# A change to a kernel

A Trainium2 kernel in Tile for eight cores. Each change is traced through the code before it is run; then its result is given, and at the end why.

## The inputs

From the reference program:

~~~python
D_MODEL = 1024
BATCH = 1
SEQ = 1024
DEPTH = 1
ATT_HEADS = 8
HEAD_DIM = 64
ATT_WIDTH = ATT_HEADS * HEAD_DIM
CONV_GROUPS = 8
CONV_WIDTH = D_MODEL - ATT_WIDTH
CONV_K = 3
FFN_CONV_K = 3
D_FF = 2816
Q_BLOCK = 128
RMS_EPS = 1e-6
IN_COLS = 3 * ATT_WIDTH + 3 * CONV_WIDTH + 2 * D_MODEL
IN_SPLITS = (ATT_WIDTH, 2 * ATT_WIDTH, 3 * ATT_WIDTH,
             3 * ATT_WIDTH + CONV_WIDTH, 3 * ATT_WIDTH + 2 * CONV_WIDTH,
             3 * ATT_WIDTH + 3 * CONV_WIDTH, 3 * ATT_WIDTH + 3 * CONV_WIDTH + D_MODEL)
kernel_name = "hybrid_stickbreak_shortconv_convffn"
_drawn_inputs = setup_float32
def setup_float32(seed: int = 0) -> dict:
    key = jax.random.key(0)
    ks = jax.random.split(key, 14)
    f32 = jnp.float32
    def nrm(k, shape, fan_in):
        return jax.random.normal(k, shape, f32) * (fan_in ** -0.5)
    def gain(k):
        return 1.0 + 0.05 * jax.random.normal(k, (DEPTH, D_MODEL), f32)
    return {
        "x": jax.random.normal(ks[0], (BATCH, SEQ, D_MODEL), f32),
        "norm_mix_pre": gain(ks[1]),
        "w_in": nrm(ks[2], (DEPTH, D_MODEL, IN_COLS), D_MODEL),
        "conv_mix_w": nrm(ks[3], (DEPTH, CONV_K, CONV_WIDTH), CONV_K),
        "w_att_branch": nrm(ks[4], (DEPTH, ATT_WIDTH, D_MODEL), ATT_WIDTH),
        "w_conv_branch": nrm(ks[5], (DEPTH, CONV_WIDTH, D_MODEL), CONV_WIDTH),
        "w_out": nrm(ks[6], (DEPTH, D_MODEL, D_MODEL), D_MODEL),
        "norm_mix_post": gain(ks[7]),
        "norm_ffn_pre": gain(ks[8]),
        "w_up": nrm(ks[9], (DEPTH, D_MODEL, 2 * D_FF), D_MODEL),
        "conv_ffn_w": nrm(ks[10], (DEPTH, FFN_CONV_K, 2 * D_FF), FFN_CONV_K),
        "w_down": nrm(ks[11], (DEPTH, D_FF, D_MODEL), D_FF),
        "norm_ffn_post": gain(ks[12]),
    }
def setup_float32(seed=0):
    import zlib
    import numpy as np
    out = dict(_drawn_inputs(seed))
    spreads = {}
    factors = {}
    for name, (base, spread) in spreads.items():
        noise = np.random.default_rng([zlib.crc32(name.encode()), seed]).standard_normal(out[name].shape)
        drawn = base * np.exp(spread * noise) if base else spread * noise
        out[name] = __import__('jax').numpy.asarray(drawn.astype(out[name].dtype))
    for name, factor in factors.items():
        out[name] = (out[name] * factor).astype(out[name].dtype)
    return out
def setup_inputs():
    return {k: jnp.asarray(v).astype(jnp.bfloat16) for k, v in setup_float32(0).items()}
~~~

## The kernel

This version passes the check below.

~~~python
import numpy as np
import concourse.bass as bass
from concourse import mybir
from concourse import masks
from concourse.libnrt import PhysicalAddress, get_dma_mask_from_physical, logical_to_physical_core_id
from concourse.replica_groups import get_hbm_peer
dt = mybir.dt
BF = dt.bfloat16
F32 = dt.float32
AF = mybir.ActivationFunctionType
ALU = mybir.AluOpType
ENG = mybir.EngineType
GROUPS = [list(range(8))]
EPS = 1e-6
NB = 66
def input_shard_spec():
    return {"conv_mix_w": (None, None, ("core_a", "core_b", "hbm")), "w_down": (None, "hbm", None)}
def overlap(ap2d, col0, n, stride, width):
    part = list(ap2d.ap)[0]
    return bass.AP(ap2d.tensor, ap2d.offset + col0, [list(part), [stride, n], [1, width]])
def kernel(tc, ins, outs):
    with tc.manual_schedule(engines={ENG.Pool, ENG.SP}):
        body(tc, ins, outs)
def body(tc, ins, outs):
    nc = tc.nc
    x, w_in, w_up, w_down = ins["x"], ins["w_in"], ins["w_up"], ins["w_down"]
    out = outs[0]
    V, S, T, G = nc.vector, nc.scalar, nc.tensor, nc.gpsimd
    pid = nc.sync.partition_id()
    maskdram = nc.inline_tensor(
        np.array([[0.0] * 2 + [1.0] * 2] + [[1.0] * 4] * 7, dtype=np.float32), name="halo_mask")
    def after(later, earlier):
        tc.add_manual_dep(
            later.ins, earlier.ins.name,
            mybir.DependencyInfo(mybir.DependencyClass.Sync, mybir.DependencyReason.DATA),
            reason="pace the weight stream")
    loads = []
    def wload(o, i, lag=4):
        d = nc.sync.dma_start(out=o, in_=i)
        if len(loads) >= lag:
            after(d, loads[-lag])
        loads.append(d)
        return d
    with tc.sbuf_pool(name="keep", bufs=1) as keep, tc.sbuf_pool(name="big", bufs=1) as big, \
            tc.psum_pool(name="ps", bufs=1) as ps:
        def bank(tag, bufs, dtype=F32, cols=512):
            return ps.tile([128, cols], dtype, tag=tag, bufs=bufs, name=tag)
        mm = lambda dtype=F32, cols=512: bank("mm", 2, dtype, cols)
        cur = [0]
        def at(off, shape, dtype, name):
            n = int(np.prod(shape[1:])) * (4 if dtype == F32 else 2)
            cur[0] = off + (n + 31) // 32 * 32
            return big.tile(shape, dtype, name=name, offset=off)
        nxt = lambda shape, dtype, name: at(cur[0], shape, dtype, name)
        R0, R1, R2 = 0, 16384, 32768
        hall = [at(R0 + 8192 * h, [128, 8, 8, 64], BF, f"hall{h}") for h in range(2)]
        cur[0] = R1
        wT = [nxt([128, 8, 128], BF, f"wT{i}") for i in range(5)]
        xo = nxt([128, 1024], BF, "xo")
        xn = nxt([128, 1024], BF, "xn")
        hmine = nxt([128, 2, 8, 64], BF, "hmine")
        cur[0] = R2
        wac = nxt([128, 8, 1024], BF, "wac")
        wo = nxt([128, 8, 1024], BF, "wo")
        wu = [nxt([128, 2, 8, 256 if j < 5 else 128], BF, f"wu{j}") for j in range(6)]
        wd = [nxt([128, 1024], BF, f"wd{j}") for j in range(11)]
        R4 = cur[0]
        qz = nxt([128, 1024], BF, "qz")
        kz = nxt([128, 1024], BF, "kz")
        vcb = nxt([128, 1024], BF, "vcb")
        vtok = nxt([128, 8, 128], BF, "vtok")
        cv = nxt([128, 1024], BF, "cv")
        ut = nxt([128, 1026], BF, "ut")
        es = [nxt([128, 512], F32, f"e{i}") for i in range(3)]
        sps = [nxt([128, 512], BF, f"sp{i}") for i in range(3)]
        ws = [nxt([128, 512], BF, f"w{i}") for i in range(3)]
        tss = [nxt([128, 512], BF, f"ts{i}") for i in range(2)]
        ident = keep.tile([128, 128], BF, name="ident")
        onesm = keep.tile([128, 128], BF, name="onesm")
        pairm = keep.tile([128, 128], F32, name="pairm")
        vecs = keep.tile([128, 160], F32, name="vecs")
        epsc = keep.tile([128, 1], F32, name="epsc")
        xT = keep.tile([128, 2, 8, NB], BF, name="xT")
        x1T = keep.tile([128, 2, 8, NB], BF, name="x1T")
        h2 = [keep.tile([128, 2, 8, NB], BF, name=f"h2_{h}") for h in range(2)]
        frecv = [keep.tile([128, 512], BF, name=f"frecv{h}") for h in range(2)]
        sg = keep.tile([128, 2, 8, NB], F32, name="sg")
        x1tok = [keep.tile([128, 512], BF, name=f"x1tok{h}") for h in range(2)]
        g_fpost = keep.tile([128, 512], BF, name="g_fpost")
        oc = keep.tile([128, 1026], BF, name="oc")
        gs = keep.tile([128, 2, 1026], BF, name="gs")
        ocin = [keep.tile([128, 8, NB], BF, name=f"ocin{h}") for h in range(2)]
        gsin = [keep.tile([128, 2, 8, NB], BF, name=f"gsin{h}") for h in range(2)]
        ntri = keep.tile([128, 128], BF, name="ntri")
        nones = keep.tile([128, 128], BF, name="nones")
        m01 = keep.tile([128, 128], BF, name="m01")
        mneg = keep.tile([128, 128], BF, name="mneg")
        s1 = keep.tile([90, 128], BF, name="s1")
        s3 = keep.tile([3, 128], BF, name="s3")
        cmix = keep.tile([128, 3], F32, name="cmix")
        hm4 = keep.tile([4, 1], F32, name="hm4")
        xh = keep.tile([4, 1024], BF, name="xh")
        ssq = keep.tile([128, 2], F32, name="ssq")
        rstd = keep.tile([128, 1], F32, name="rstd")
        s0 = keep.tile([8, 128], BF, name="s0")
        g_pre = keep.tile([128, 8], F32, name="g_pre")
        g_post = vecs[:, 8:16]
        g_ffn = vecs[:, 16:24]
        def cw(i, c):
            o = 24 + 33 * (c // 11) + 11 * i + c % 11
            return vecs[:, o:o + 1]
        apid = S.partition_id()
        nc.sync.dma_start(out=xo[0:64, :], in_=x[0, bass.ds(pid * 64, 64), :])
        S.dma_start(out=xo[64:128, :], in_=x[0, bass.ds(apid * 64 + 512, 64), :])
        S.preload_act_table_set("natural_log_exp_and_others")
        V.memset(s3[:], 0.0)
        V.memset(s1[:], 0.0)
        g8 = lambda nm: ins[nm][0].rearrange("(a b) -> a b", b=128)
        nc.sync.dma_start(out=s0[:], in_=g8("norm_mix_pre"))
        def win(t, half, c0, n):
            src = w_in[0].rearrange("(k p) c -> p k c", p=128)
            return wload(wT[t][:, :, half: half + n], src[:, :, bass.ds(c0, n)], lag=6)
        win(0, 0, pid * 64, 64)
        win(0, 64, pid * 64 + 512, 64)
        win(1, 0, pid * 64 + 1024, 64)
        win(1, 64, pid * 64 + 1536, 64)
        pb = pid % 2
        with tc.collective(replica_groups=GROUPS, shared_outs=[hall[0][:], hall[1][:]], sems=2, stream="h") as cc:
            masks.make_identity(nc, ident[:])
            V.memset(epsc[:], EPS)
            V.memset(onesm[:], 1.0 / 1024)
            masks.make_lower_triangular(nc, ntri[:], val=-1.0, diag=True)
            G.memset(nones[:], -1.0)
            G.memset(m01[:], 1.0)
            G.affine_select(out=m01[:], in_=m01[:], pattern=[[1, 128]], compare_op=ALU.is_gt,
                            fill=0.0, base=0, channel_multiplier=-1)
            G.memset(mneg[:], 0.0)
            G.affine_select(out=mneg[:], in_=mneg[:], pattern=[[1, 128]], compare_op=ALU.is_gt,
                            fill=-1e30, base=0, channel_multiplier=-1)
            V.memset(oc[:, 0:2], 0.0)
            V.memset(ut[:, 0:2], 0.0)
            V.memset(qz[64:128, :], 0.0)
            V.memset(kz[64:128, :], 0.0)
            V.memset(vtok[:, :, 64:128], 0.0)
            V.memset(gs[:, :, 0:2], 0.0)
            pv0 = bank("av", 2, BF, 1024)
            T.transpose(pv0[:, 0:8], s0[:], ident[0:8, 0:8])
            V.tensor_copy(g_pre[:], pv0[:, 0:8])
            S.activation(xn[:, 0:512], xo[:, 0:512], AF.Square, accum_out=ssq[:, 0:1])
            V.scalar_tensor_tensor(xn[:, 512:1024], xo[:, 512:1024], 1.0, xo[:, 512:1024], op0=ALU.mult, op1=ALU.mult,
                                   accum_out=ssq[:, 1:2])
            V.tensor_tensor(rstd[:], ssq[:, 0:1], ssq[:, 1:2], op=ALU.add)
            S.activation(rstd[:], rstd[:], AF.Ln, bias=epsc[:], scale=1.0 / 1024)
            S.activation(rstd[:], rstd[:], AF.Exp, scale=-0.5)
            V.tensor_scalar(xn[:], xo[:], rstd[:], None, op0=ALU.mult)
            pt = [mm(BF, 512) for h in range(2)]
            for h in range(2):
                for k in range(8):
                    T.transpose(pt[h][:, k * 64:(k + 1) * 64], xn[64 * h:64 * h + 64, k * 128:(k + 1) * 128],
                                ident[64 * h:64 * h + 64, 64 * h:64 * h + 64])
                hm = V.tensor_tensor(hmine[:, h], pt[h][:].rearrange("p (k t) -> p k t", t=64),
                                     g_pre[:].unsqueeze(2).to_broadcast([128, 8, 64]), op=ALU.mult)
            for h in range(2):
                inc = cc.remote_dma_broadcast_einops(
                    hall[h][:].rearrange("p r k t -> p r (k t)"), hmine[:, h].rearrange("p k t -> p (k t)"),
                    remote_sem=cc.sems[h], repeat="R p f -> S p R f")
            for h in range(2):
                cc.wait_inc(cc.sems[h], inc, acquire=[hall[h][:]])
        scratch = bank("av", 2)
        for _ in range(8):
            T.matmul(scratch[:], hmine[:, 0, 0:2, :].rearrange("p a b -> p (a b)"),
                     hmine[:, 0].rearrange("p a b -> p (a b)"), start=True, stop=True)
        nc.sync.dma_start(out=xh[0:2, :], in_=x[0, bass.ds((pid * 64 + 1022) % 1024, 2), :])
        nc.sync.dma_start(out=xh[2:4, :], in_=x[0, bass.ds(pid * 64 + 510, 2), :])
        nc.sync.dma_start(out=hm4[:], in_=maskdram[bass.ds(pid, 1), :].rearrange("a b -> b a"))
        def small_vectors():
            pv = mm(BF, 1024)
            T.transpose(pv[:, 0:90], s1[:], ident[0:90, 0:90])
            T.transpose(pv[:, 156:159], s3[:], ident[0:3, 0:3])
            d = V.tensor_copy(vecs[:, 0:90], pv[:, 0:90])
            tc.add_manual_dep(d.ins, hm.ins.name, mybir.DependencyInfo(
                mybir.DependencyClass.NoSync, mybir.DependencyReason.DATA), reason="behind the first norm")
            V.tensor_copy(cmix[:], pv[:, 156:159])
        d = win(2, 0, pid * 64 + 2048, 64)
        after(d, hm)
        win(2, 64, pid * 64 + 2560, 64)
        win(3, 0, pid * 128 + 3072, 128)
        win(4, 0, pid * 128 + 4096, 128)
        nc.sync.dma_start(out=s1[8:16, :], in_=g8("norm_mix_post"))
        nc.sync.dma_start(out=s1[16:24, :], in_=g8("norm_ffn_pre"))
        nc.sync.dma_start(out=s3[:, 64:128], in_=ins["conv_mix_w"][0, :, :])
        cfw = ins["conv_ffn_w"][0].rearrange("i (c b) -> i c b", b=128)
        for part in range(2):
            for i in range(3):
                c0 = 24 + 33 * part + 11 * i
                nc.sync.dma_start(out=s1[c0:c0 + 11, :], in_=cfw[i, bass.ds(pb * 11 + 22 * part, 11), :])
        for r in range(0, 8, 2):
            wload(wac[0:64, r:r + 2, :], ins["w_att_branch"][0].rearrange("(r c) n -> c r n", c=64)[:, r:r + 2, :])
            wload(wac[64:128, r:r + 2, :], ins["w_conv_branch"][0].rearrange("(r c) n -> c r n", c=64)[:, r:r + 2, :])
        for b in range(2):
            wload(g_fpost[64 * b:64 * b + 64, :],
                  ins["norm_ffn_post"][0:1, 512 * b:512 * b + 512].to_broadcast([64, 512]))
        for k in range(8):
            wload(wo[:, k, :], ins["w_out"][0].rearrange("(k p) n -> p k n", p=128)[:, k, :])
        upv = w_up[0].rearrange("(k p) c -> p k c", p=128)
        for j in range(6):
            n = 256 if j < 5 else 128
            for part in range(2):
                for kk in range(0, 8, 4):
                    wload(wu[j][:, part, kk:kk + 4], upv[:, kk:kk + 4, bass.ds(pb * 1408 + 2816 * part + 256 * j, n)])
        for j in range(11):
            wload(wd[j][:], w_down[0, 128 * j:128 * (j + 1), :])
        def proj(t, h):
            p = mm()
            for k in range(8):
                T.matmul(p[:].rearrange("p (r t) -> p r t", t=64), wT[t][:, k, :], hall[h][:, :, k, :],
                         start=(k == 0), stop=(k == 7))
            return p
        cnt = {"e": 0, "sp": 0, "w": 0, "ts": 0}
        def rot(lst, key):
            cnt[key] += 1
            return lst[(cnt[key] - 1) % len(lst)]
        def gates(h):
            for gi in range(2):
                p = proj(3 + gi, h)
                V.tensor_scalar(gs[:, gi, 2 + 512 * h: 514 + 512 * h], p[:], -80.0, None, op0=ALU.max)
        def exchange_gates(h):
            with tc.collective(replica_groups=GROUPS, shared_outs=[gsin[h][:]], sems=1, stream=f"g{h}") as cc:
                inc = 0
                for gi in range(2):
                    inc += cc.remote_dma_broadcast_einops(
                        gsin[h][:, gi], overlap(gs[:, gi], 512 * h, 8, 64, NB),
                        remote_sem=cc.sems[0], rearrange="R p S f -> S p R f")
                cc.wait_inc(cc.sems[0], inc, acquire=[gsin[h][:]])
        def exchange_heads(h):
            with tc.collective(replica_groups=GROUPS, shared_outs=[ocin[h][:]], sems=1, stream=f"o{h}") as cc:
                inc = cc.remote_dma_broadcast_einops(
                    ocin[h][:], overlap(oc[:], 512 * h, 8, 64, NB),
                    remote_sem=cc.sems[0], rearrange="R p S f -> S p R f")
                cc.wait_inc(cc.sems[0], inc, acquire=[ocin[h][:]])
        L, H = slice(0, 64), slice(64, 128)
        def qkv(h):
            t0 = 512 * h
            c = slice(t0, t0 + 512)
            p = proj(0, h)
            S.mul(qz[L, c], p[L, :], 0.125)
            V.tensor_copy(kz[L, c], p[H, :])
            p = proj(1, h)
            V.tensor_copy(vcb[:, c], p[:])
            pvt = mm(BF, 512)
            for j in range(4):
                T.transpose(pvt[:, j * 64:(j + 1) * 64], vcb[L, t0 + 128 * j: t0 + 128 * (j + 1)], ident[0:64, 0:64])
            V.tensor_copy(vtok[:, 4 * h:4 * h + 4, 0:64], pvt[:, 0:256].rearrange("p (j d) -> p j d", d=64))
        def attention(h):
            t0 = 512 * h
            top = 4 * h + 3
            av = bank("av", 2)
            prev = None
            for i in range(top, -1, -1):
                c0 = max(0, 128 * (i - 4 * h))
                diag = i >= 4 * h
                n = 512 - c0
                cs = slice(c0, 512)
                ki = kz[:, 128 * i:128 * (i + 1)]
                qi = qz[:, t0 + c0: t0 + 512]
                z = bank("z", 2)
                T.matmul(z[:, cs], ki, qi, start=True, stop=True)
                e = rot(es, "e")
                S.activation(e[:, cs], z[:, cs], AF.Exp)
                S.activation(e[:, cs], e[:, cs], AF.Ln, bias=1.0)
                sp = rot(sps, "sp")
                V.scalar_tensor_tensor(sp[:, cs], e[:, cs], 40.0, z[:, cs], op0=ALU.min, op1=ALU.max)
                if diag:
                    V.tensor_tensor(sp[:, c0:c0 + 128], sp[:, c0:c0 + 128], m01[:], op=ALU.mult)
                P = bank("P", 2)
                T.matmul(P[:, cs], ki, qi, start=True, stop=False)
                if diag:
                    T.matmul(P[:, c0:c0 + 128], ident[:], mneg[:], start=False, stop=False)
                if prev is not None:
                    pc = max(0, 128 * (i + 1 - 4 * h))
                    T.matmul(P[:, pc:512], nones[:], prev[:, pc:512], start=False, stop=False)
                T.matmul(P[:, cs], ntri[:], sp[:, cs], start=False, stop=True)
                w = rot(ws, "w")
                S.activation(w[:, cs], P[:, cs], AF.Exp)
                vi = vtok[:, i, :]
                if diag:
                    T.matmul(av[:, c0:c0 + 128], vi, w[:, c0:c0 + 128], start=(i == top), stop=False)
                    if n > 128:
                        T.matmul(av[:, c0 + 128:512], vi, w[:, c0 + 128:512], start=False, stop=(i == 0))
                else:
                    T.matmul(av[:], vi, w[:], start=False, stop=(i == 0))
                if i > 0:
                    if prev is None:
                        prev = sp
                    else:
                        nt = rot(tss, "ts")
                        pc = max(0, 128 * (i + 1 - 4 * h))
                        V.tensor_tensor(nt[:, pc:512], prev[:, pc:512], sp[:, pc:512], op=ALU.add)
                        if pc > c0:
                            V.tensor_copy(nt[:, c0:pc], sp[:, c0:pc])
                        prev = nt
            V.tensor_copy(oc[0:64, 2 + t0:2 + t0 + 512], av[0:64, :])
        def conv(h):
            t0 = 512 * h
            p = proj(2, h)
            c = cv[H, t0:t0 + 512]
            V.tensor_copy(c, p[0:64, :])
            V.tensor_tensor(ut[H, 2 + t0:514 + t0], p[H, :], c, op=ALU.mult)
            V.tensor_scalar(c, ut[H, t0:t0 + 512], cmix[H, 0:1], None, op0=ALU.mult)
            V.scalar_tensor_tensor(c, ut[H, t0 + 1:t0 + 513], cmix[H, 1:2], c, op0=ALU.mult, op1=ALU.add)
            V.scalar_tensor_tensor(c, ut[H, t0 + 2:t0 + 514], cmix[H, 2:3], c, op0=ALU.mult, op1=ALU.add)
            V.tensor_tensor(oc[H, 2 + t0:514 + t0], c, vcb[H, t0:t0 + 512], op=ALU.mult)
        def residual():
            V.tensor_scalar(xh[:], xh[:], hm4[:], None, op0=ALU.mult)
            pr = mm(BF, 1024)
            for k in range(8):
                T.transpose(pr[:, k * 128:(k + 1) * 128], xo[:, k * 128:(k + 1) * 128], ident[:])
            V.tensor_copy(xT[:, :, :, 2:NB], pr[:].rearrange("p (k h t) -> p h k t", h=2, t=64))
            pr2 = mm(BF, 1024)
            for k in range(8):
                T.transpose(pr2[:, k * 4:(k + 1) * 4], xh[:, k * 128:(k + 1) * 128], ident[0:4, 0:4])
            V.tensor_copy(xT[:, :, :, 0:2], pr2[:, 0:32].rearrange("p (k h t) -> p h k t", h=2, t=2))
        def newton_rsqrt(ms, n):
            v, y, t = [keep.tile([128, NB], F32, name=f"rs{i}", tag=f"rs{i}", bufs=1)[:, 0:n] for i in range(3)]
            V.tensor_scalar(v, ms, EPS, None, op0=ALU.add)
            V.tensor_scalar(y.bitcast(dt.int32), v.bitcast(dt.int32), -0.5, 1597463007.0, op0=ALU.mult, op1=ALU.add)
            for _ in range(3):
                V.scalar_tensor_tensor(t, v, -0.5, y, op0=ALU.mult, op1=ALU.mult)
                V.tensor_tensor(t, t, y, op=ALU.mult)
                V.scalar_tensor_tensor(y, t, 1.5, y, op0=ALU.add, op1=ALU.mult)
            return y
        def rsqrt(ms, n, scale=1.0):
            r = keep.tile([128, NB], F32, name="r", tag="r", bufs=4)[:, 0:n]
            S.activation(r, ms, AF.Ln, bias=epsc[:], scale=scale)
            S.activation(r, r, AF.Exp, scale=-0.5)
            return r
        def sigmoid(h):
            S.activation(sg[:], gsin[h][:], AF.Exp, scale=-1.0)
            S.activation(sg[:], sg[:], AF.Ln, bias=1.0)
            S.activation(gsin[h][:], sg[:], AF.Exp, scale=-1.0)
        def mid(h):
            mg = keep.tile([128, 8, NB], BF, name=f"mg{h}")
            for b in range(2):
                ya, yc = bank("z", 2), bank("P", 2)
                for c in range(4):
                    ct = 4 * b + c
                    for r in range(8):
                        T.matmul(ya[:, c * NB:(c + 1) * NB], wac[0:64, r, ct * 128:(ct + 1) * 128], ocin[h][0:64, r, :],
                                 start=(r == 0), stop=(r == 7))
                        T.matmul(yc[:, c * NB:(c + 1) * NB], wac[64:128, r, ct * 128:(ct + 1) * 128], ocin[h][64:128, r, :],
                                 start=(r == 0), stop=(r == 7))
                v3 = lambda p: p[:, 0:4 * NB].rearrange("p (c t) -> p c t", t=NB)
                t1 = keep.tile([128, 4, NB], BF, name="t1", tag="t1", bufs=2)
                t2 = keep.tile([128, 4, NB], BF, name="t2", tag="t2", bufs=2)
                for gi, (t, y) in enumerate(((t1, ya), (t2, yc))):
                    V.tensor_tensor(t[:], v3(y), gsin[h][:, gi, 4 * b:4 * b + 4, :], op=ALU.mult)
                V.tensor_tensor(mg[:, 4 * b:4 * b + 4, :], t1[:], t2[:], op=ALU.add)
            ms = bank("av", 2)
            m2 = [bank("z", 2), bank("P", 2)]
            for kb in range(2):
                for b in range(2):
                    for c in range(4):
                        ct = 4 * b + c
                        for k in range(4 * kb, 4 * kb + 4):
                            T.matmul(m2[b][:, c * NB:(c + 1) * NB], wo[:, k, ct * 128:(ct + 1) * 128], mg[:, k, :],
                                     start=(k == 0 and c == 0), stop=(k == 7 and c == 3))
            m2g = keep.tile([128, 8, NB], F32, name="m2g", tag="m2g", bufs=1)
            for b in range(2):
                sq = keep.tile([128, 4 * NB], BF, name="sq", tag="sq", bufs=2)
                S.activation(sq[:], m2[b][:, 0:4 * NB], AF.Square)
                V.tensor_tensor(m2g[:, 4 * b:4 * b + 4, :], m2[b][:, 0:4 * NB].rearrange("p (c t) -> p c t", t=NB),
                                g_post[:, 4 * b:4 * b + 4].unsqueeze(2).to_broadcast([128, 4, NB]), op=ALU.mult)
                for c in range(4):
                    T.matmul(ms[:, 0:NB], onesm[:], sq[:, c * NB:(c + 1) * NB],
                             start=(b == 0 and c == 0), stop=(b == 1 and c == 3))
            r1 = rsqrt(ms[:, 0:NB], NB)
            ms2 = bank("av", 2)
            x1h = x1T[:, h]
            for b in range(2):
                a = keep.tile([128, 4, NB], BF, name="aa", tag="aa", bufs=2)
                cs = slice(4 * b, 4 * b + 4)
                V.tensor_tensor(a[:], m2g[:, cs, :], r1.unsqueeze(1).to_broadcast([128, 4, NB]), op=ALU.mult)
                V.tensor_tensor(x1h[:, cs, :], a[:], xT[:, h, cs, :], op=ALU.add)
                sq = keep.tile([128, 4, NB], BF, name="sq", tag="sq", bufs=2)
                S.activation(sq[:], x1h[:, cs, :], AF.Square)
                for c in range(4):
                    T.matmul(ms2[:, 0:NB], onesm[:], sq[:, c, :],
                             start=(b == 0 and c == 0), stop=(b == 1 and c == 3))
            r2 = rsqrt(ms2[:, 0:NB], NB)
            hg = keep.tile([128, 8, NB], BF, name="hg", tag="hg", bufs=1)
            V.tensor_tensor(hg[:], x1h, g_ffn.unsqueeze(2).to_broadcast([128, 8, NB]), op=ALU.mult)
            V.tensor_tensor(h2[h][:, 0], hg[:], r2.unsqueeze(1).to_broadcast([128, 8, NB]), op=ALU.mult)
        def to_pair(dst, src, name):
            with tc.collective(replica_groups=GROUPS, shared_outs=[dst], sems=1, stream=name) as cc:
                for arm in tc.SwitchCoreId([ENG.Pool], n=128):
                    peer = get_hbm_peer(arm.pa)
                    cc.remote_dma(dst, src, remote_sem=cc.sems[0], pid=peer.peer_pid,
                                  routing_id=peer.peer_routing_id, dma_engine_mask=peer.peer_dma_mask)
                cc.wait_inc(cc.sems[0], 16, acquire=[dst], expected_ns=1500)
        qkv(0)
        attention(0)
        qkv(1)
        small_vectors()
        attention(1)
        conv(0)
        exchange_heads(0)
        gates(0)
        exchange_gates(0)
        conv(1)
        gates(1)
        exchange_gates(1)
        exchange_heads(1)
        sigmoid(0)
        sigmoid(1)
        V.tensor_tensor(pairm[:, 0:64], ident[:, 0:64], ident[:, 64:128], op=ALU.add)
        V.tensor_scalar(pairm[:, 64:128], pairm[:, 0:64], 1.0 / 1024, None, op0=ALU.mult)
        V.tensor_copy(pairm[:, 0:64], pairm[:, 64:128])
        residual()
        mid(0)
        to_pair(h2[0][:, 1], h2[0][:, 0], "h2a")
        mid(1)
        to_pair(h2[1][:, 1], h2[1][:, 0], "h2b")
        tc.keep_in_program_order(S.preload_act_table_set("gelu_apprx_tanh_and_others"))
        cur[0] = R4
        pT = [nxt([128, 11, 2, 64], BF, f"pT{h}") for h in range(2)]
        t0s = [nxt([128, 2, 64], F32, f"t0_{i}") for i in range(8)]
        gls = [nxt([128, 2, 64], BF, f"gl{i}") for i in range(4)]
        yos = [nxt([128, 512], BF, f"yo{h}") for h in range(2)]
        yts = [nxt([128, 512], BF, f"yt{h}") for h in range(2)]
        fsend = [nxt([128, 512], BF, f"fsend{h}") for h in range(2)]
        fj = nxt([128, 512], BF, "fj")
        yall = [at(R0 + 8192 * h, [128, 8, 512], BF, f"yall{h}") for h in range(2)]
        tags = [("mm", 2), ("z", 2), ("P", 2)]
        c2 = {"u": 0, "t": 0, "g": 0}
        def up(j, h):
            tag, bufs = tags[c2["u"] % 3]
            c2["u"] += 1
            p = bank(tag, bufs)
            ts = []
            for part in (1, 0):
                u = p[:, part * 2 * NB: (part + 1) * 2 * NB].rearrange("p (s t) -> p s t", t=NB)
                for k in range(8):
                    T.matmul(u, wu[j // 2][:, part, k, (j % 2) * 128:(j % 2) * 128 + 128],
                             h2[h][:, :, k, :], start=(k == 0), stop=(k == 7))
            for part in (1, 0):
                ct = 11 * part + j
                u = p[:, part * 2 * NB: (part + 1) * 2 * NB].rearrange("p (s t) -> p s t", t=NB)
                t0 = t0s[c2["t"] % 8][:]
                c2["t"] += 1
                S.activation(t0, u[:, :, 0:64], AF.Copy, scale=cw(0, ct))
                V.scalar_tensor_tensor(t0, u[:, :, 1:65], cw(1, ct), t0, op0=ALU.mult, op1=ALU.add)
                V.scalar_tensor_tensor(t0, u[:, :, 2:66], cw(2, ct), t0, op0=ALU.mult, op1=ALU.add)
                ts.append(t0)
            gl = gls[c2["g"] % 4][:]
            c2["g"] += 1
            S.activation(gl, ts[0], AF.Gelu_apprx_tanh)
            (V if h == 0 else G).tensor_tensor(pT[h][:, j], gl, ts[1], op=ALU.mult)
        def tokens(h):
            px = mm(BF, 512)
            for k in range(8):
                b = k // 4
                T.transpose(px[64 * b:64 * b + 64, 128 * (k % 4):128 * (k % 4) + 128], x1T[:, h, k, 2:NB], ident[:])
            V.tensor_copy(x1tok[h][:], px[:])
        def down(h):
            fp, f = bank("av", 2), bank("av", 2)
            for slot, acc in ((1, fp), (0, f)):
                for j in range(11):
                    for b in range(2):
                        T.matmul(acc[64 * b:64 * b + 64, :], pT[h][:, j, slot], wd[j][:, 512 * b:512 * (b + 1)],
                                 start=(j == 0), stop=(j == 10 and slot == 1))
                if slot == 1:
                    S.copy(fsend[h][:, 0:256], fp[:, 0:256])
                    V.tensor_copy(fsend[h][:, 256:512], fp[:, 256:512])
                    to_pair(frecv[h][:], fsend[h][:], f"f{h}")
            T.matmul(f[:], ident[:], frecv[h][:], start=False, stop=True)
            fs = keep.tile([128, 1], F32, name=f"fs{h}")
            S.activation(fj[:], f[:], AF.Square, accum_out=fs[:])
            pm = mm()
            T.matmul(pm[:, 0:1], pairm[:], fs[:], start=True, stop=True)
            fr = rsqrt(pm[:, 0:1], 1) if h == 1 else newton_rsqrt(pm[:, 0:1], 1)
            V.scalar_tensor_tensor(yts[h][:], f[:], fr, g_fpost[:], op0=ALU.mult, op1=ALU.mult)
            V.tensor_tensor(yos[h][:], yts[h][:], x1tok[h][:], op=ALU.add)
        for h in range(2):
            V.memset(yall[h][:], 0.0)
        def send(h):
            with tc.collective(replica_groups=GROUPS, shared_outs=[yall[h][:]], sems=1, stream=f"y{h}") as cc:
                for arm in tc.SwitchCoreId([ENG.Pool], n=128):
                    r = arm.logical % 8
                    dst = logical_to_physical_core_id(arm.logical - r, arm.node_id_4)
                    pa = PhysicalAddress.from_phys(dst, node_id=arm.node_id_4)
                    cc.remote_dma(yall[h][:, r, :], yos[h][:], remote_sem=cc.sems[0], pid=pa.pnc, routing_id=pa.rid,
                                  dma_engine_mask=get_dma_mask_from_physical(int(arm), dst))
                    if r == 0:
                        base = arm.logical
                        n = sum(get_dma_mask_from_physical(
                            logical_to_physical_core_id(base + q, arm.node_id_4), dst).bit_count() for q in range(8))
                        cc.wait_inc(cc.sems[0], n, acquire=[yall[h][:]], expected_ns=1500)
            for b in range(2):
                o = out[0, 512 * h:512 * (h + 1), 512 * b:512 * (b + 1)].rearrange("(r t) c -> t r c", t=64)
                (nc.sync if b == 0 else nc.scalar).dma_start(out=o, in_=yall[h][64 * b:64 * b + 64, :, :])
        for h in range(2):
            for j in range(11):
                up(j, h)
            if h == 1:
                tc.keep_in_program_order(S.preload_act_table_set("natural_log_exp_and_others"))
            tokens(h)
            down(h)
            send(h)
~~~

## The check

Each version is built for the chip and then run in the instruction-level simulator with its race detector on. The run must end, and the outputs must be finite and agree with the reference within bounds. A version can fail by a data race, a semaphore race, a deadlock, NaN or inf, wrong values, a read of memory that it has not written, or a refusal by the build. The simulator fills memory that was never written with NaN and refuses most reads of bytes that still belong to an earlier tile. Tile gives a tile its slot at its first write; tiles of one tag take their slots in the order in which the code first writes them, while other ready work may be reordered; a deadlock over slots is found when the kernel is built.

## Change 1, to the kernel above

~~~diff
--- before.py
+++ after.py
@@ -34,6 +34,12 @@
             later.ins, earlier.ins.name,
             mybir.DependencyInfo(mybir.DependencyClass.Sync, mybir.DependencyReason.DATA),
             reason="pace the weight stream")
+    def behind(later, earlier):
+        tc.add_manual_dep(
+            later.ins, earlier.ins.name,
+            mybir.DependencyInfo(mybir.DependencyClass.NoSync, mybir.DependencyReason.DATA),
+            reason="issue order")
+        return later
     loads = []
     def wload(o, i, lag=4):
         d = nc.sync.dma_start(out=o, in_=i)
@@ -53,12 +59,12 @@
             return big.tile(shape, dtype, name=name, offset=off)
         nxt = lambda shape, dtype, name: at(cur[0], shape, dtype, name)
         R0, R1, R2 = 0, 16384, 32768
-        hall = [at(R0 + 8192 * h, [128, 8, 8, 64], BF, f"hall{h}") for h in range(2)]
+        hall = [[at(R0 + 8192 * h + 4096 * q, [128, 8, 4, 64], BF, f"hall{h}{q}") for q in range(2)] for h in range(2)]
         cur[0] = R1
         wT = [nxt([128, 8, 128], BF, f"wT{i}") for i in range(5)]
         xo = nxt([128, 1024], BF, "xo")
         xn = nxt([128, 1024], BF, "xn")
-        hmine = nxt([128, 2, 8, 64], BF, "hmine")
+        hmine = [[nxt([128, 4, 64], BF, f"hmine{h}{q}") for q in range(2)] for h in range(2)]
         cur[0] = R2
         wac = nxt([128, 8, 1024], BF, "wac")
         wo = nxt([128, 8, 1024], BF, "wo")
@@ -77,6 +83,9 @@
         tss = [nxt([128, 512], BF, f"ts{i}") for i in range(2)]
         ident = keep.tile([128, 128], BF, name="ident")
         onesm = keep.tile([128, 128], BF, name="onesm")
+        onesm4 = keep.tile([128, 128], BF, name="onesm4")
+        g_postB = keep.tile([128, 8, NB], BF, name="g_postB")
+        g_ffnB = keep.tile([128, 8, NB], BF, name="g_ffnB")
         pairm = keep.tile([128, 128], F32, name="pairm")
         vecs = keep.tile([128, 160], F32, name="vecs")
         epsc = keep.tile([128, 1], F32, name="epsc")
@@ -84,7 +93,6 @@
         x1T = keep.tile([128, 2, 8, NB], BF, name="x1T")
         h2 = [keep.tile([128, 2, 8, NB], BF, name=f"h2_{h}") for h in range(2)]
         frecv = [keep.tile([128, 512], BF, name=f"frecv{h}") for h in range(2)]
-        sg = keep.tile([128, 2, 8, NB], F32, name="sg")
         x1tok = [keep.tile([128, 512], BF, name=f"x1tok{h}") for h in range(2)]
         g_fpost = keep.tile([128, 512], BF, name="g_fpost")
         oc = keep.tile([128, 1026], BF, name="oc")
@@ -125,10 +133,11 @@
         win(1, 0, pid * 64 + 1024, 64)
         win(1, 64, pid * 64 + 1536, 64)
         pb = pid % 2
-        with tc.collective(replica_groups=GROUPS, shared_outs=[hall[0][:], hall[1][:]], sems=2, stream="h") as cc:
+        with tc.collective(replica_groups=GROUPS, shared_outs=[t[:] for hh in hall for t in hh], sems=4, stream="h") as cc:
             masks.make_identity(nc, ident[:])
             V.memset(epsc[:], EPS)
             V.memset(onesm[:], 1.0 / 1024)
+            V.memset(onesm4[:], 1.0 / 4096)
             masks.make_lower_triangular(nc, ntri[:], val=-1.0, diag=True)
             G.memset(nones[:], -1.0)
             G.memset(m01[:], 1.0)
@@ -146,33 +155,31 @@
             pv0 = bank("av", 2, BF, 1024)
             T.transpose(pv0[:, 0:8], s0[:], ident[0:8, 0:8])
             V.tensor_copy(g_pre[:], pv0[:, 0:8])
-            S.activation(xn[:, 0:512], xo[:, 0:512], AF.Square, accum_out=ssq[:, 0:1])
-            V.scalar_tensor_tensor(xn[:, 512:1024], xo[:, 512:1024], 1.0, xo[:, 512:1024], op0=ALU.mult, op1=ALU.mult,
-                                   accum_out=ssq[:, 1:2])
-            V.tensor_tensor(rstd[:], ssq[:, 0:1], ssq[:, 1:2], op=ALU.add)
-            S.activation(rstd[:], rstd[:], AF.Ln, bias=epsc[:], scale=1.0 / 1024)
-            S.activation(rstd[:], rstd[:], AF.Exp, scale=-0.5)
-            V.tensor_scalar(xn[:], xo[:], rstd[:], None, op0=ALU.mult)
-            pt = [mm(BF, 512) for h in range(2)]
             for h in range(2):
+                R = slice(64 * h, 64 * h + 64)
+                S.activation(xn[R, 0:512], xo[R, 0:512], AF.Square, accum_out=ssq[R, 0:1])
+                V.scalar_tensor_tensor(xn[R, 512:1024], xo[R, 512:1024], 1.0, xo[R, 512:1024], op0=ALU.mult, op1=ALU.mult,
+                                       accum_out=ssq[R, 1:2])
+                V.tensor_tensor(rstd[R], ssq[R, 0:1], ssq[R, 1:2], op=ALU.add)
+                S.activation(rstd[R], rstd[R], AF.Ln, bias=epsc[R], scale=1.0 / 1024)
+                S.activation(rstd[R], rstd[R], AF.Exp, scale=-0.5)
+                V.tensor_scalar(xn[R], xo[R], rstd[R], None, op0=ALU.mult)
+                pt = mm(BF, 512)
                 for k in range(8):
-                    T.transpose(pt[h][:, k * 64:(k + 1) * 64], xn[64 * h:64 * h + 64, k * 128:(k + 1) * 128],
-                                ident[64 * h:64 * h + 64, 64 * h:64 * h + 64])
-                hm = V.tensor_tensor(hmine[:, h], pt[h][:].rearrange("p (k t) -> p k t", t=64),
-                                     g_pre[:].unsqueeze(2).to_broadcast([128, 8, 64]), op=ALU.mult)
+                    T.transpose(pt[:, k * 64:(k + 1) * 64], xn[R, k * 128:(k + 1) * 128], ident[R, R])
+                for q in range(2):
+                    hm = V.tensor_tensor(hmine[h][q][:], pt[:, 256 * q:256 * q + 256].rearrange("p (k t) -> p k t", t=64),
+                                         g_pre[:, 4 * q:4 * q + 4].unsqueeze(2).to_broadcast([128, 4, 64]), op=ALU.mult)
+                    inc = cc.remote_dma_broadcast_einops(
+                        hall[h][q][:].rearrange("p r k t -> p r (k t)"), hmine[h][q][:].rearrange("p k t -> p (k t)"),
+                        remote_sem=cc.sems[2 * h + q], repeat="R p f -> S p R f")
             for h in range(2):
-                inc = cc.remote_dma_broadcast_einops(
-                    hall[h][:].rearrange("p r k t -> p r (k t)"), hmine[:, h].rearrange("p k t -> p (k t)"),
-                    remote_sem=cc.sems[h], repeat="R p f -> S p R f")
-            for h in range(2):
-                cc.wait_inc(cc.sems[h], inc, acquire=[hall[h][:]])
+                for q in range(2):
+                    cc.wait_inc(cc.sems[2 * h + q], inc, acquire=[hall[h][q][:]])
         scratch = bank("av", 2)
-        for _ in range(8):
-            T.matmul(scratch[:], hmine[:, 0, 0:2, :].rearrange("p a b -> p (a b)"),
-                     hmine[:, 0].rearrange("p a b -> p (a b)"), start=True, stop=True)
-        nc.sync.dma_start(out=xh[0:2, :], in_=x[0, bass.ds((pid * 64 + 1022) % 1024, 2), :])
-        nc.sync.dma_start(out=xh[2:4, :], in_=x[0, bass.ds(pid * 64 + 510, 2), :])
-        nc.sync.dma_start(out=hm4[:], in_=maskdram[bass.ds(pid, 1), :].rearrange("a b -> b a"))
+        for _ in range(10):
+            T.matmul(scratch[:, 0:256], hmine[0][0][:, 0:2, :].rearrange("p a b -> p (a b)"),
+                     hmine[0][0][:].rearrange("p a b -> p (a b)"), start=True, stop=True)
         def small_vectors():
             pv = mm(BF, 1024)
             T.transpose(pv[:, 0:90], s1[:], ident[0:90, 0:90])
@@ -181,11 +188,16 @@
             tc.add_manual_dep(d.ins, hm.ins.name, mybir.DependencyInfo(
                 mybir.DependencyClass.NoSync, mybir.DependencyReason.DATA), reason="behind the first norm")
             V.tensor_copy(cmix[:], pv[:, 156:159])
+            V.tensor_scalar(g_postB[:], g_post.unsqueeze(2).to_broadcast([128, 8, NB]), 0.5, None, op0=ALU.mult)
+            V.tensor_copy(g_ffnB[:], g_ffn.unsqueeze(2).to_broadcast([128, 8, NB]))
         d = win(2, 0, pid * 64 + 2048, 64)
         after(d, hm)
         win(2, 64, pid * 64 + 2560, 64)
         win(3, 0, pid * 128 + 3072, 128)
         win(4, 0, pid * 128 + 4096, 128)
+        nc.sync.dma_start(out=xh[0:2, :], in_=x[0, bass.ds((pid * 64 + 1022) % 1024, 2), :])
+        nc.sync.dma_start(out=xh[2:4, :], in_=x[0, bass.ds(pid * 64 + 510, 2), :])
+        nc.sync.dma_start(out=hm4[:], in_=maskdram[bass.ds(pid, 1), :].rearrange("a b -> b a"))
         nc.sync.dma_start(out=s1[8:16, :], in_=g8("norm_mix_post"))
         nc.sync.dma_start(out=s1[16:24, :], in_=g8("norm_ffn_pre"))
         nc.sync.dma_start(out=s3[:, 64:128], in_=ins["conv_mix_w"][0, :, :])
@@ -213,17 +225,20 @@
         def proj(t, h):
             p = mm()
             for k in range(8):
-                T.matmul(p[:].rearrange("p (r t) -> p r t", t=64), wT[t][:, k, :], hall[h][:, :, k, :],
+                T.matmul(p[:].rearrange("p (r t) -> p r t", t=64), wT[t][:, k, :], hall[h][k // 4][:, :, k % 4, :],
                          start=(k == 0), stop=(k == 7))
             return p
         cnt = {"e": 0, "sp": 0, "w": 0, "ts": 0}
         def rot(lst, key):
             cnt[key] += 1
             return lst[(cnt[key] - 1) % len(lst)]
+        gate_ops = []
         def gates(h):
             for gi in range(2):
                 p = proj(3 + gi, h)
-                V.tensor_scalar(gs[:, gi, 2 + 512 * h: 514 + 512 * h], p[:], -80.0, None, op0=ALU.max)
+                g = S.activation(gs[:, gi, 2 + 512 * h: 514 + 512 * h], p[:], AF.Tanh, scale=0.5)
+                behind(g, gate_set)
+                gate_ops.append(g)
         def exchange_gates(h):
             with tc.collective(replica_groups=GROUPS, shared_outs=[gsin[h][:]], sems=1, stream=f"g{h}") as cc:
                 inc = 0
@@ -251,6 +266,13 @@
             for j in range(4):
                 T.transpose(pvt[:, j * 64:(j + 1) * 64], vcb[L, t0 + 128 * j: t0 + 128 * (j + 1)], ident[0:64, 0:64])
             V.tensor_copy(vtok[:, 4 * h:4 * h + 4, 0:64], pvt[:, 0:256].rearrange("p (j d) -> p j d", d=64))
+        last_exp = [None]
+        rs_set, rs_ops, gelus = [], [], []
+        def table_set(name, *earlier):
+            d = S.preload_act_table_set(name)
+            for e in earlier:
+                behind(d, e)
+            return d
         def attention(h):
             t0 = 512 * h
             top = 4 * h + 3
@@ -281,7 +303,7 @@
                     T.matmul(P[:, pc:512], nones[:], prev[:, pc:512], start=False, stop=False)
                 T.matmul(P[:, cs], ntri[:], sp[:, cs], start=False, stop=True)
                 w = rot(ws, "w")
-                S.activation(w[:, cs], P[:, cs], AF.Exp)
+                last_exp[0] = S.activation(w[:, cs], P[:, cs], AF.Exp)
                 vi = vtok[:, i, :]
                 if diag:
                     T.matmul(av[:, c0:c0 + 128], vi, w[:, c0:c0 + 128], start=(i == top), stop=False)
@@ -331,13 +353,9 @@
             return y
         def rsqrt(ms, n, scale=1.0):
             r = keep.tile([128, NB], F32, name="r", tag="r", bufs=4)[:, 0:n]
-            S.activation(r, ms, AF.Ln, bias=epsc[:], scale=scale)
-            S.activation(r, r, AF.Exp, scale=-0.5)
+            behind(S.activation(r, ms, AF.Ln, bias=epsc[:], scale=scale), rs_set[-1])
+            rs_ops.append(S.activation(r, r, AF.Exp, scale=-0.5))
             return r
-        def sigmoid(h):
-            S.activation(sg[:], gsin[h][:], AF.Exp, scale=-1.0)
-            S.activation(sg[:], sg[:], AF.Ln, bias=1.0)
-            S.activation(gsin[h][:], sg[:], AF.Exp, scale=-1.0)
         def mid(h):
             mg = keep.tile([128, 8, NB], BF, name=f"mg{h}")
             for b in range(2):
@@ -353,7 +371,7 @@
                 t1 = keep.tile([128, 4, NB], BF, name="t1", tag="t1", bufs=2)
                 t2 = keep.tile([128, 4, NB], BF, name="t2", tag="t2", bufs=2)
                 for gi, (t, y) in enumerate(((t1, ya), (t2, yc))):
-                    V.tensor_tensor(t[:], v3(y), gsin[h][:, gi, 4 * b:4 * b + 4, :], op=ALU.mult)
+                    V.scalar_tensor_tensor(t[:], gsin[h][:, gi, 4 * b:4 * b + 4, :], 1.0, v3(y), op0=ALU.add, op1=ALU.mult)
                 V.tensor_tensor(mg[:, 4 * b:4 * b + 4, :], t1[:], t2[:], op=ALU.add)
             ms = bank("av", 2)
             m2 = [bank("z", 2), bank("P", 2)]
@@ -369,9 +387,9 @@
                 sq = keep.tile([128, 4 * NB], BF, name="sq", tag="sq", bufs=2)
                 S.activation(sq[:], m2[b][:, 0:4 * NB], AF.Square)
                 V.tensor_tensor(m2g[:, 4 * b:4 * b + 4, :], m2[b][:, 0:4 * NB].rearrange("p (c t) -> p c t", t=NB),
-                                g_post[:, 4 * b:4 * b + 4].unsqueeze(2).to_broadcast([128, 4, NB]), op=ALU.mult)
+                                g_postB[:, 4 * b:4 * b + 4, :], op=ALU.mult)
                 for c in range(4):
-                    T.matmul(ms[:, 0:NB], onesm[:], sq[:, c * NB:(c + 1) * NB],
+                    T.matmul(ms[:, 0:NB], onesm4[:], sq[:, c * NB:(c + 1) * NB],
                              start=(b == 0 and c == 0), stop=(b == 1 and c == 3))
             r1 = rsqrt(ms[:, 0:NB], NB)
             ms2 = bank("av", 2)
@@ -388,7 +406,7 @@
                              start=(b == 0 and c == 0), stop=(b == 1 and c == 3))
             r2 = rsqrt(ms2[:, 0:NB], NB)
             hg = keep.tile([128, 8, NB], BF, name="hg", tag="hg", bufs=1)
-            V.tensor_tensor(hg[:], x1h, g_ffn.unsqueeze(2).to_broadcast([128, 8, NB]), op=ALU.mult)
+            V.tensor_tensor(hg[:], x1h, g_ffnB[:], op=ALU.mult)
             V.tensor_tensor(h2[h][:, 0], hg[:], r2.unsqueeze(1).to_broadcast([128, 8, NB]), op=ALU.mult)
         def to_pair(dst, src, name):
             with tc.collective(replica_groups=GROUPS, shared_outs=[dst], sems=1, stream=name) as cc:
@@ -402,16 +420,16 @@
         qkv(1)
         small_vectors()
         attention(1)
+        gate_set = table_set("exp_and_others", last_exp[0])
         conv(0)
         exchange_heads(0)
+        conv(1)
         gates(0)
         exchange_gates(0)
-        conv(1)
+        exchange_heads(1)
         gates(1)
         exchange_gates(1)
-        exchange_heads(1)
-        sigmoid(0)
-        sigmoid(1)
+        rs_set.append(table_set("natural_log_exp_and_others", *gate_ops))
         V.tensor_tensor(pairm[:, 0:64], ident[:, 0:64], ident[:, 64:128], op=ALU.add)
         V.tensor_scalar(pairm[:, 64:128], pairm[:, 0:64], 1.0 / 1024, None, op0=ALU.mult)
         V.tensor_copy(pairm[:, 0:64], pairm[:, 64:128])
@@ -420,16 +438,18 @@
         to_pair(h2[0][:, 1], h2[0][:, 0], "h2a")
         mid(1)
         to_pair(h2[1][:, 1], h2[1][:, 0], "h2b")
-        tc.keep_in_program_order(S.preload_act_table_set("gelu_apprx_tanh_and_others"))
+        gelu_set = table_set("gelu_apprx_tanh_and_others", *rs_ops)
         cur[0] = R4
         pT = [nxt([128, 11, 2, 64], BF, f"pT{h}") for h in range(2)]
-        t0s = [nxt([128, 2, 64], F32, f"t0_{i}") for i in range(8)]
+        t0s = [nxt([128, 2, 64], F32, f"t0_{i}") for i in range(22)]
         gls = [nxt([128, 2, 64], BF, f"gl{i}") for i in range(4)]
         yos = [nxt([128, 512], BF, f"yo{h}") for h in range(2)]
-        yts = [nxt([128, 512], BF, f"yt{h}") for h in range(2)]
+        yts = [nxt([128, 512], F32, f"yt{h}") for h in range(2)]
         fsend = [nxt([128, 512], BF, f"fsend{h}") for h in range(2)]
         fj = nxt([128, 512], BF, "fj")
         yall = [at(R0 + 8192 * h, [128, 8, 512], BF, f"yall{h}") for h in range(2)]
+        for h in range(2):
+            G.memset(yall[h][:], 0.0)
         tags = [("mm", 2), ("z", 2), ("P", 2)]
         c2 = {"u": 0, "t": 0, "g": 0}
         def up(j, h):
@@ -445,7 +465,7 @@
             for part in (1, 0):
                 ct = 11 * part + j
                 u = p[:, part * 2 * NB: (part + 1) * 2 * NB].rearrange("p (s t) -> p s t", t=NB)
-                t0 = t0s[c2["t"] % 8][:]
+                t0 = t0s[c2["t"] % 22][:]
                 c2["t"] += 1
                 S.activation(t0, u[:, :, 0:64], AF.Copy, scale=cw(0, ct))
                 V.scalar_tensor_tensor(t0, u[:, :, 1:65], cw(1, ct), t0, op0=ALU.mult, op1=ALU.add)
@@ -453,8 +473,8 @@
                 ts.append(t0)
             gl = gls[c2["g"] % 4][:]
             c2["g"] += 1
-            S.activation(gl, ts[0], AF.Gelu_apprx_tanh)
-            (V if h == 0 else G).tensor_tensor(pT[h][:, j], gl, ts[1], op=ALU.mult)
+            gelus.append(behind(S.activation(gl, ts[0], AF.Gelu_apprx_tanh), gelu_set))
+            V.tensor_tensor(pT[h][:, j], gl, ts[1], op=ALU.mult)
         def tokens(h):
             px = mm(BF, 512)
             for k in range(8):
@@ -466,22 +486,21 @@
             for slot, acc in ((1, fp), (0, f)):
                 for j in range(11):
                     for b in range(2):
+                        if slot == 0 and j == 9 and b == 0:
+                            T.matmul(f[:], ident[:], frecv[h][:], start=False, stop=False)
                         T.matmul(acc[64 * b:64 * b + 64, :], pT[h][:, j, slot], wd[j][:, 512 * b:512 * (b + 1)],
-                                 start=(j == 0), stop=(j == 10 and slot == 1))
+                                 start=(j == 0), stop=(j == 10))
                 if slot == 1:
                     S.copy(fsend[h][:, 0:256], fp[:, 0:256])
                     V.tensor_copy(fsend[h][:, 256:512], fp[:, 256:512])
                     to_pair(frecv[h][:], fsend[h][:], f"f{h}")
-            T.matmul(f[:], ident[:], frecv[h][:], start=False, stop=True)
             fs = keep.tile([128, 1], F32, name=f"fs{h}")
             S.activation(fj[:], f[:], AF.Square, accum_out=fs[:])
+            V.tensor_tensor(yts[h][:], f[:], g_fpost[:], op=ALU.mult)
             pm = mm()
             T.matmul(pm[:, 0:1], pairm[:], fs[:], start=True, stop=True)
             fr = rsqrt(pm[:, 0:1], 1) if h == 1 else newton_rsqrt(pm[:, 0:1], 1)
-            V.scalar_tensor_tensor(yts[h][:], f[:], fr, g_fpost[:], op0=ALU.mult, op1=ALU.mult)
-            V.tensor_tensor(yos[h][:], yts[h][:], x1tok[h][:], op=ALU.add)
-        for h in range(2):
-            V.memset(yall[h][:], 0.0)
+            V.scalar_tensor_tensor(yos[h][:], yts[h][:], fr, x1tok[h][:], op0=ALU.mult, op1=ALU.add)
         def send(h):
             with tc.collective(replica_groups=GROUPS, shared_outs=[yall[h][:]], sems=1, stream=f"y{h}") as cc:
                 for arm in tc.SwitchCoreId([ENG.Pool], n=128):
@@ -497,12 +516,12 @@
                         cc.wait_inc(cc.sems[0], n, acquire=[yall[h][:]], expected_ns=1500)
             for b in range(2):
                 o = out[0, 512 * h:512 * (h + 1), 512 * b:512 * (b + 1)].rearrange("(r t) c -> t r c", t=64)
-                (nc.sync if b == 0 else nc.scalar).dma_start(out=o, in_=yall[h][64 * b:64 * b + 64, :, :])
+                nc.sync.dma_start(out=o, in_=yall[h][64 * b:64 * b + 64, :, :])
         for h in range(2):
             for j in range(11):
                 up(j, h)
             if h == 1:
-                tc.keep_in_program_order(S.preload_act_table_set("natural_log_exp_and_others"))
+                rs_set.append(table_set("natural_log_exp_and_others", *gelus[-2:]))
             tokens(h)
             down(h)
             send(h)
~~~

### Trace

1. Inventory in diff order.
- `behind`: a NoSync edge helper.
- `hall` and `hmine` are split by k-half into four tiles each.
- New keep tiles `onesm4`, `g_postB`, `g_ffnB`; `sg` removed.
- Collective "h" goes from 2 to 4 semaphores. The first norm runs per row half, with sends inside the loop.
- Warm-up matmuls become 10 of width 256. The `xh` and `hm4` loads move later.
- `gates` now uses Tanh; the sigmoid passes are removed; `mid` rescales.
- Table-set loads are pinned by edges. `conv(1)` and `exchange_heads(1)` move earlier.
- `t0s` goes to 22, `yts` to F32, and the `yall` memset goes to Pool and earlier. The h=1 product goes from Pool to Vector.
- In `down`, the `frecv` matmul moves inside the chain and the epilogue is refactored. The output DMAs all go to SP.

2. Split gather. Each `hall[h][q]` is 8·4·64·2 = 4096 bytes, at 0, 4096, 8192 and 12288, ending at R1 = 16384. The four `hmine` tiles are 512 bytes each, 2048 together, as before. In `proj`, k=0 reads `hall[h][0][:, :, 0, :]`, k=3 slot 3 of q=0, k=4 slot 0 of q=1, and k=7 slot 3 of q=1. The writer takes `pt[:, 256*q:...]`, which is k = 4q to 4q+3, with gains `g_pre[:, 4*q:4*q+4]`. The indices agree.

3. Semaphores of "h". The sends use `cc.sems[2*h+q]` = 0, 1, 2, 3, one send each, and the waits use the same indices. Can the last `inc` be wrong for an earlier send? All four transfers have shape [128, 256] to [128, 8, 256], so the value is common. No two of one core's four in-flight sends share a semaphore, so one of the four cannot fill another's count.

4. Per-half norm. For h=1, R = 64:128 on `xo`, `xn`, `ssq`, `rstd` and `epsc`, so every operand starts at partition 64. The two SBUF inputs of `scalar_tensor_tensor` are the same slice, hence the same quadrant. `xn[R]` is scratch and is then overwritten by the scale, which waits on `rstd[R]`, and that on both sums. Transposes use `ident[R, R]`, as before. `pt` takes one "mm" bank per h. Vector's q=0 multiply follows all eight transposes in program order, and same-bank pairs across engines are serialised, so there is no collision between k=7 and the read.

5. Warm-up. The stationary operand is 2·64 = 128 columns, the moving one 4·64 = 256, the output `scratch[:, 0:256]`. Nothing reads it.

6. Moved loads. `xh` and `hm4` are read first in `residual`, far later. The SP stream stops at `after(d, hm)`. Does `hm` need a later SP load? It needs `xo` and `s0`, both issued earlier, so there is no cycle.

7. Sigmoid arithmetic. The gate now holds tanh(z/2), and `mid` forms `(gsin + 1.0) * y`, twice the gated value. Then `m2` is doubled. `onesm4` = 1/4096 against squares of 4v² gives the mean over 1024, so `r1` is the true one. `m2g` multiplies by `g_postB` = 0.5·g, cancelling the two. The halo `gs[:, :, 0:2]` is 0, giving factor 1 against `oc` of 0: product 0. bf16 tanh near -1 costs about 2^-9 absolute, small against a gate near 0.5. The operand pair is `gsin` in SBUF and `y` in PSUM, one PSUM tensor, which is legal.

8. New constants. `g_postB` and `g_ffnB` are written in `small_vectors`, after `vecs[:, 0:90]` in program order, and cover columns 8:24 of `vecs`. `mid` reads them afterwards. `onesm4` is memset whole.

9. Table sets. `exp_and_others` holds tanh, which the Trainium skill's ScalarE page on activation LUTs lists. Could an attention Ln fall after `gate_set`? The load is behind the last weight Exp, whose `P` needs `sp` of i=0 and `prev` of all earlier i, so every Ln precedes it. A stray Exp would still be served. `rs_set[0]` follows four tanh ops, `gelu_set` four rsqrt Exps; each tanh, each rsqrt Ln and each gelu carries its own edge. The final load is behind only `gelus[-2:]`. An earlier gelu slipping past is not excluded by an edge alone, though each is ready earlier and has priority. The back end's pass also places loads before activations needing them. All edges point backward in program order, so no cycle forms.

10. Order of exchanges. Pool runs heads(0), gates(0), heads(1), gates(1) on every core, the same order. Heads(0) reads `oc` columns 0 to 513; `conv(1)` writes from 514, disjoint. Heads(1) reads 512 to 1025 after `attention(1)` and `conv(1)`. `gs` splits at 514 likewise. Removed sigmoid: `mid` reads `gsin[h]` directly, acquired by `wait_inc`.

11. Space. R4 = 32768 + 32768 + 45056 + 22528 = 133120. The attention and `conv` scratch is 26656, ending at 159776. The new tail is 5632 + 22·512 = 11264 + 1024 + 2048 + 4096 + 2048 + 1024 = 27136, ending at 160256: 480 more. Keep gains 256 + 1056 + 1056 and loses 4224, so the total falls. The new tail overlays attention and `conv` tiles only, whose releases gate the first writes.

12. `yall` on Pool. It overlays the `hall` tiles; their last reader is `gates(1)` on TensorE, which needs nothing from Pool later than exchanges already behind it. Pool memset of SBUF is legal. It precedes `send`, where the collective with `shared_outs` yall orders peers' writes.

13. `down`. Slot 0 runs j=0 to 8 for both b, then identity on all 128 partitions with start=False, then j=9 and j=10, stop at 10. Does any start clear the other half? b=0 covers quadrants 0 and 1, b=1 quadrants 2 and 3; `first_mm` clears only written quadrants, and both starts (j=0) come before identity. At identity all bits are set, so it adds. Could it hang? `frecv` needs the peer's slot 1 product, which does not itself need that `frecv`, so there is no circular wait. The fp, f, fp, f sequence on two "av" slots is unchanged.

14. Epilogue. ScalarE's Square and Vector's `f*g_fpost` read the same bank; the per-bank tracker serialises two engines. The result `(f·g)·fr + x1tok` equals the old one, with an F32 middle. `yts` and `x1tok` both start at partition 0. `t0s[... % 22]` cycles per 11 calls of two; reuse by h=1 is an ordinary tracked overwrite. The product on Vector has legal SBUF inputs, and Pool loses work ahead of `send(0)`.

15. Output DMAs on SP write disjoint column halves. They wait on `yall[h]`; no later SP load is needed by that producer.

16. Weighing. No fault was found. The riskiest access is the mid-chain identity matmul over two open partition groups, closed by both `start=(j == 0)` matmuls being issued before it. The remaining risk is the loosely ordered last table load and unseen builder checks. The forecast is that the version passes.

Verdict before the run: it passes the check (chance of passing: 84 in 100).

### Result

The version passed the check.

## Why change 1 passed

A near version read memory that it had not written, or went out of bounds:

~~~text
concourse.bass_interp.WorkerFailure: Worker process crashed during simulation: 2 (exit code 1), 5 (exit code 1), 6 (exit code 1)
Worker 2 raised RuntimeError: Attempt to read data for sbuf tensor yall0_1512 (id: 158) accessed memory that's potentially conflicting with
- hall00_107 (line 59, id: 6)
- hall01_108 (line 59, id: 7)
~~~

From that version to this one:

~~~diff
--- before.py
+++ after.py
@@ -449,4 +449,6 @@
         fj = nxt([128, 512], BF, "fj")
         yall = [at(R0 + 8192 * h, [128, 8, 512], BF, f"yall{h}") for h in range(2)]
+        for h in range(2):
+            G.memset(yall[h][:], 0.0)
         tags = [("mm", 2), ("z", 2), ("P", 2)]
         c2 = {"u": 0, "t": 0, "g": 0}
~~~

The place that could most easily have broken is `yall`, laid over the bytes of `hall`. `yall[0]` covers bytes 0 to 8191 from R0, exactly those of `hall00` and `hall01`, 4096 bytes each. In `send`, every core's `cc.remote_dma(yall[h][:, r, :], ...)` goes to one destination, the core with `r == 0`. The other seven cores receive nothing in `yall`, yet every core runs `nc.sync.dma_start(out=o, in_=yall[h][64 * b:64 * b + 64, :, :])`. On those seven the only writer of these bytes as `yall` is `G.memset(yall[h][:], 0.0)`.

The change deletes `V.memset(yall[h][:], 0.0)` and puts the Pool memset in directly after `yall` is made. It writes both tiles whole, before `send`, and takes the bytes over from `hall`, whose last readers are the matmuls of `gates`.

The near version differs in that loop alone. Workers 2, 5 and 6 crashed, and worker 2's read of `yall0_1512` met `hall00_107` and `hall01_108`. The reader is likely the output DMA, since nothing else reads `yall`; the message does not name the instruction. The rule is the checker's: most reads of bytes that still belong to an earlier tile are refused.

The trace in hindsight. The forecast was right. Step 12 comes nearest: it sees that the memset overlays `hall` and precedes `send`. It stops short of the main point, that seven cores receive nothing and still read `yall`, so the memset is their only write. Step 15 treats the output DMAs without asking who fills those bytes there, and step 16 names the identity matmul as the riskiest access instead. One statement is false, without bearing on the verdict: step 14 says that Pool loses work ahead of `send(0)`. The old line was `(V if h == 0 else G)`, so only the h=1 products left Pool, and in Pool's program order they stood after `send(0)` and ahead of `send(1)`. Step 9 rested on a guess about scheduler priority for the last table load; the pass shows no fault there in the simulator, and says nothing about the chip. The pass also agrees with steps 7 and 13 on the rescaled gate and the moved matmul.

To carry over. When a change deletes or moves the memset of a tile that overlays an older one and is filled by remote sends, list for each core who writes the tile before that core reads it. A core that receives nothing but runs the same output DMA depends on that memset alone.
